# A change to a kernel

A Trainium2 kernel in Tile. Each change is traced through the code before it is run; then its result is given, and at the end why.

## The reference

~~~python
import jax, jax.numpy as jnp
from jax import lax
import numpy as np
D_MODEL = 2048
BATCH = 1
SEQ = 512
DEPTH = 1
CHUNK = 64
N_MIXERS = 2
EPS = 1e-6
SSM_EXPAND = 2
D_INNER = SSM_EXPAND * D_MODEL
SSM_HEADDIM = 64
SSM_HEADS = D_INNER // SSM_HEADDIM
SSM_GROUPS = 8
SSM_HEADS_PER_GROUP = SSM_HEADS // SSM_GROUPS
SSM_STATE = 128
SSM_CONV = 4
SSD_CHUNK = CHUNK
CONV_DIM = D_INNER + 2 * SSM_GROUPS * SSM_STATE
SSM_IN = D_INNER + CONV_DIM + SSM_HEADS
DT_MIN = 1e-3
DT_MAX = 1e-1
POOL_EXPAND = 2
D_POOL = POOL_EXPAND * D_MODEL
POOL_WINDOWS = (2, 4, 8, 16)
POOL_GROUPS = len(POOL_WINDOWS)
POOL_GROUP_DIM = D_POOL // POOL_GROUPS
kernel_name = "hybrid_ssd_multiscale_pool_trunk"
def rmsnorm(x, g):
    xf = x.astype(jnp.float32)
    y = xf * lax.rsqrt(jnp.mean(xf * xf, axis=-1, keepdims=True) + EPS)
    return (y * g.astype(jnp.float32)).astype(x.dtype)
def causal_depthwise_conv(x, w, b):
    k_taps = w.shape[0]
    length = x.shape[1]
    xp = jnp.pad(x, ((0, 0), (k_taps - 1, 0), (0, 0)))
    y = b
    for k in range(k_taps):
        y = y + xp[:, k:k + length] * w[k]
    return y
def ssd_chunked_scan(xdt, a_dt, bm, cm):
    bsz, length, g, r, p = xdt.shape
    n = bm.shape[-1]
    n_chunks = length // SSD_CHUNK
    def to_chunks(t):
        t = t.reshape((bsz, n_chunks, SSD_CHUNK) + t.shape[2:])
        return jnp.moveaxis(t, 1, 0)
    mask = jnp.tril(jnp.ones((SSD_CHUNK, SSD_CHUNK), dtype=bool))[None, :, :, None, None]
    def step(state, inp):
        xc, ac, bc, cc = inp
        cs = jnp.cumsum(ac, axis=1)
        seg = cs[:, :, None] - cs[:, None, :]
        decay = jnp.exp(jnp.where(mask, seg, -jnp.inf))
        cb = jnp.einsum("blgn,bsgn->blsg", cc, bc)
        y_diag = jnp.einsum("blsg,blsgr,bsgrp->blgrp", cb, decay, xc)
        y_off = jnp.einsum("blgn,bgrpn,blgr->blgrp", cc, state, jnp.exp(cs))
        last = cs[:, -1]
        w_in = jnp.exp(last[:, None] - cs)
        new_state = state * jnp.exp(last)[..., None, None] + jnp.einsum(
            "bsgn,bsgr,bsgrp->bgrpn", bc, w_in, xc)
        return new_state, y_diag + y_off
    state0 = jnp.zeros((bsz, g, r, p, n), jnp.float32)
    _, ys = lax.scan(step, state0, (to_chunks(xdt), to_chunks(a_dt), to_chunks(bm), to_chunks(cm)))
    return jnp.moveaxis(ys, 0, 1).reshape(bsz, length, g, r, p)
def ssm_mixer(h, w_in, conv_w, conv_b, dt_bias, a_log, d_skip, norm_g, w_out):
    bsz, length, _ = h.shape
    g, r, p, n = SSM_GROUPS, SSM_HEADS_PER_GROUP, SSM_HEADDIM, SSM_STATE
    proj = h @ w_in
    z = proj[..., :D_INNER]
    xbc = proj[..., D_INNER:D_INNER + CONV_DIM]
    dt = proj[..., D_INNER + CONV_DIM:]
    xbc = jax.nn.silu(causal_depthwise_conv(xbc, conv_w, conv_b)).astype(jnp.float32)
    xs = xbc[..., :D_INNER].reshape(bsz, length, g, r, p)
    bm = xbc[..., D_INNER:D_INNER + g * n].reshape(bsz, length, g, n)
    cm = xbc[..., D_INNER + g * n:].reshape(bsz, length, g, n)
    dt = jax.nn.softplus(dt.astype(jnp.float32) + dt_bias.astype(jnp.float32))
    dt = dt.reshape(bsz, length, g, r)
    a = -jnp.exp(a_log.astype(jnp.float32)).reshape(g, r)
    y = ssd_chunked_scan(xs * dt[..., None], dt * a, bm, cm)
    y = y + d_skip.astype(jnp.float32).reshape(g, r, 1) * xs
    y = y.reshape(bsz, length, D_INNER) * jax.nn.silu(z.astype(jnp.float32))
    y = rmsnorm(y, norm_g)
    return y.astype(h.dtype) @ w_out
def pool_mixer(h, w_in, w_group, scale, w_out):
    bsz, length, _ = h.shape
    proj = h @ w_in
    u = proj[..., :D_POOL].astype(jnp.float32).reshape(bsz, length, POOL_GROUPS, POOL_GROUP_DIM)
    gate = proj[..., D_POOL:].astype(jnp.float32)
    cs = jnp.cumsum(u, axis=1)
    pos = jnp.arange(1, length + 1, dtype=jnp.int32)
    means = []
    for gi, win in enumerate(POOL_WINDOWS):
        c = cs[:, :, gi]
        shifted = jnp.pad(c, ((0, 0), (win, 0), (0, 0)))[:, :length]
        cnt = jnp.minimum(pos, win).astype(jnp.float32)[None, :, None]
        means.append((c - shifted) / cnt)
    mixed = jnp.stack(means, axis=2) - u
    mixed = jnp.einsum("blgc,gcd->blgd", mixed, w_group.astype(jnp.float32))
    mixed = mixed.reshape(bsz, length, D_POOL) * scale.astype(jnp.float32)
    y = mixed * jax.nn.silu(gate)
    return y.astype(h.dtype) @ w_out
def setup_inputs(seed: int = 0) -> dict:
    key = jax.random.key(seed)
    ks = jax.random.split(key, 20)
    n_a = (DEPTH + N_MIXERS - 1) // N_MIXERS
    n_b = DEPTH // N_MIXERS
    f32 = jnp.float32
    x = jax.random.normal(ks[0], (BATCH, SEQ, D_MODEL), f32)
    ln_g = 1.0 + 0.05 * jax.random.normal(ks[1], (DEPTH, D_MODEL), f32)
    final_g = 1.0 + 0.05 * jax.random.normal(ks[2], (D_MODEL,), f32)
    ssm_w_in = jax.random.normal(ks[3], (n_a, D_MODEL, SSM_IN), f32) * D_MODEL ** -0.5
    ssm_conv_w = jax.random.normal(ks[4], (n_a, SSM_CONV, CONV_DIM), f32) * SSM_CONV ** -0.5
    ssm_conv_b = 0.01 * jax.random.normal(ks[5], (n_a, CONV_DIM), f32)
    u_dt = jax.random.uniform(ks[6], (n_a, SSM_HEADS), f32)
    dt0 = jnp.exp(u_dt * (np.log(DT_MAX) - np.log(DT_MIN)) + np.log(DT_MIN))
    ssm_dt_bias = dt0 + jnp.log(-jnp.expm1(-dt0))
    ssm_a_log = jnp.log(jax.random.uniform(ks[7], (n_a, SSM_HEADS), f32, 1.0, 16.0))
    ssm_d = 1.0 + 0.1 * jax.random.normal(ks[8], (n_a, SSM_HEADS), f32)
    ssm_norm_g = 1.0 + 0.05 * jax.random.normal(ks[9], (n_a, D_INNER), f32)
    ssm_w_out = jax.random.normal(ks[10], (n_a, D_INNER, D_MODEL), f32) * D_INNER ** -0.5
    pool_w_in = jax.random.normal(ks[11], (n_b, D_MODEL, 2 * D_POOL), f32) * D_MODEL ** -0.5
    pool_w_group = jax.random.normal(ks[12], (n_b, POOL_GROUPS, POOL_GROUP_DIM, POOL_GROUP_DIM), f32) * POOL_GROUP_DIM ** -0.5
    pool_scale = 1.0 + 0.1 * jax.random.normal(ks[13], (n_b, D_POOL), f32)
    pool_w_out = jax.random.normal(ks[14], (n_b, D_POOL, D_MODEL), f32) * D_POOL ** -0.5
    return {"x": x, "ln_g": ln_g, "final_g": final_g,
            "ssm_w_in": ssm_w_in, "ssm_conv_w": ssm_conv_w, "ssm_conv_b": ssm_conv_b,
            "ssm_dt_bias": ssm_dt_bias, "ssm_a_log": ssm_a_log, "ssm_d": ssm_d,
            "ssm_norm_g": ssm_norm_g, "ssm_w_out": ssm_w_out,
            "pool_w_in": pool_w_in, "pool_w_group": pool_w_group,
            "pool_scale": pool_scale, "pool_w_out": pool_w_out}
def reference(x, ln_g, final_g, ssm_w_in, ssm_conv_w, ssm_conv_b, ssm_dt_bias, ssm_a_log,
              ssm_d, ssm_norm_g, ssm_w_out, pool_w_in, pool_w_group, pool_scale, pool_w_out):
    for i in range(DEPTH):
        j = i // N_MIXERS
        hn = rmsnorm(x, ln_g[i])
        if i % N_MIXERS == 0:
            x = x + ssm_mixer(hn, ssm_w_in[j], ssm_conv_w[j], ssm_conv_b[j], ssm_dt_bias[j],
                              ssm_a_log[j], ssm_d[j], ssm_norm_g[j], ssm_w_out[j])
        else:
            x = x + pool_mixer(hn, pool_w_in[j], pool_w_group[j], pool_scale[j], pool_w_out[j])
    return rmsnorm(x, final_g)
_drawn_inputs = setup_inputs
def setup_inputs(seed=0):
    import zlib
    import numpy as np
    out = dict(_drawn_inputs(seed))
    spreads = {}
    factors = {'ssm_conv_b': 5.767}
    for name, (base, spread) in spreads.items():
        noise = np.random.default_rng([zlib.crc32(name.encode()), seed]).standard_normal(out[name].shape)
        drawn = base * np.exp(spread * noise) if base else spread * noise
        out[name] = __import__('jax').numpy.asarray(drawn.astype(out[name].dtype))
    for name, factor in factors.items():
        out[name] = (out[name] * factor).astype(out[name].dtype)
    return out
~~~

## The kernel

This version passes the check below.

~~~python
from contextlib import ExitStack
import numpy as np
import concourse.bass as bass
import concourse.tile as tile
from concourse import mybir
from concourse._compat import with_exitstack
from concourse.masks import make_identity
F32 = mybir.dt.float32
F32R = mybir.dt.float32r
AF = mybir.ActivationFunctionType
ALU = mybir.AluOpType
MANUAL = {mybir.EngineType.PE, mybir.EngineType.SP}
P = 128
L = 512
DM = 2048
KT = DM // P
DI = 4096
G = 8
H = 64
HD = 64
NC = L // P
UPG = 4
NU = G * UPG
EPS = 1e-6
@with_exitstack
def mamba_layer(ctx: ExitStack, tc: tile.TileContext, d: dict, out: bass.AP):
    nc = tc.nc
    V, S, T, Q = nc.vector, nc.scalar, nc.tensor, nc.gpsimd
    sl = slice(None)
    ctx.enter_context(tc.manual_schedule(engines=MANUAL))
    const = ctx.enter_context(tc.tile_pool(name="const", bufs=1))
    wp = ctx.enter_context(tc.tile_pool(name="wp", bufs=3))
    yp0 = ctx.enter_context(tc.tile_pool(name="yp0", bufs=2))
    dram = ctx.enter_context(tc.tile_pool(name="dram", bufs=1, space=bass.MemoryType.DRAM))
    def psum(name, bufs):
        return tc.tile_pool(name=name, bufs=bufs, space=bass.MemoryType.PSUM)
    ps_mm = ctx.enter_context(psum("ps_mm", 2))
    ph1 = ExitStack()
    sp = ph1.enter_context(tc.tile_pool(name="ssd", bufs=1))
    phx = ExitStack()
    xp = phx.enter_context(tc.tile_pool(name="xhat", bufs=1, side="right"))
    ps_tr = ph1.enter_context(psum("ps_tr", 2))
    ps_yd = ph1.enter_context(psum("ps_yd", 1))
    ps_yo = ph1.enter_context(psum("ps_yo", 1))
    ps_st = ph1.enter_context(psum("ps_st", 1))
    lng = const.tile([P, KT], F32, name="lng")
    S.dma_start(lng, d["lng"])
    one = const.tile([P, 1], F32, name="one")
    V.memset(one, 1.0)
    S.activation(one, one, AF.Identity)
    par = const.tile([P, 48 * 5 + 2 * NU], F32, name="par")
    convw = par[:, 0:192].rearrange("p (t k) -> p t k", k=4)
    convb = par[:, 192:240]
    dskip = par[:, 240:240 + NU]
    ng = par[:, 240 + NU:240 + 2 * NU]
    dab = const.tile([P, 2 * H], F32, name="dab")
    dtb, expa = dab[:, 0:H], dab[:, H:2 * H]
    def load_piece(src, shape, parts=1):
        raw = wp.tile(shape, F32, name="raw", bufs=2)
        n = shape[1] // parts
        for i in range(parts):
            nc.sync.dma_start(raw[:, i * n:(i + 1) * n, :], src[:, i * n:(i + 1) * n, :])
        return raw
    def split_piece(raw, shape, parts=1):
        hi = wp.tile(shape, F32R, name="hi")
        lo = wp.tile(shape, F32R, name="lo")
        n = shape[1] // parts
        for i in range(parts):
            c = slice(i * n, (i + 1) * n)
            S.copy(out=hi[:, c, :], in_=raw[:, c, :])
            V.tensor_tensor(out=lo[:, c, :], in0=raw[:, c, :], in1=hi[:, c, :], op=ALU.subtract)
        return hi, lo
    def rsqrt_small(dst, ssq, pool, n, width, tag, bufs=1):
        v = pool.tile([P, width], F32, name=f"{tag}_v", bufs=bufs)
        V.tensor_scalar(out=v, in0=ssq, scalar1=1.0 / n, scalar2=EPS, op0=ALU.mult, op1=ALU.add)
        r = pool.tile([P, width], F32, name=f"{tag}_r", bufs=bufs)
        S.activation(r, v, AF.Sqrt)
        V.reciprocal(r, r)
        t = pool.tile([P, width], F32, name=f"{tag}_t", bufs=bufs)
        V.tensor_tensor(out=t, in0=r, in1=r, op=ALU.mult)
        V.tensor_tensor(out=t, in0=t, in1=v, op=ALU.mult)
        V.tensor_scalar(out=t, in0=t, scalar1=-0.5, scalar2=1.5, op0=ALU.mult, op1=ALU.add)
        V.tensor_tensor(out=dst, in0=r, in1=t, op=ALU.mult)
    yscr = [dram.tile([P, UPG, L], F32, name=f"yscr{g}") for g in range(G)]
    cscr = dram.tile([H, L], F32, name="cscr")
    escr = dram.tile([H, 2 * P], F32, name="escr")
    seq = [("B", 0), ("C", 0)]
    for u in range(NU):
        if u % UPG == UPG - 1 and u + 1 < NU:
            seq += [("B", (u + 1) // UPG), ("C", (u + 1) // UPG)]
        seq += [("x", u), ("z", u)]
    tile_of = {"z": 0, "x": 32, "B": 64, "C": 72}
    at = {s: i for i, s in enumerate(seq)}
    WSH = [P, 8, P]
    OSH = [P, 2, L]
    NP = 2 * len(seq)
    pieces = {}
    def w_src(n):
        kind, i = seq[n // 2]
        return d["wi"][tile_of[kind] + i, :, (n % 2) * 8:(n % 2) * 8 + 8, :]
    def get_piece(n):
        if n in pieces:
            return
        if n < NP:
            pieces[n] = split_piece(load_piece(w_src(n), WSH), WSH)
        else:
            kb, s, k2 = (n - NP) // 8, (n - NP) // 2 % 4, n % 2
            if kb < G - 1:
                pieces[n] = split_piece(load_piece(d["wo"][kb, s, :, 2 * k2:2 * k2 + 2, :], OSH), OSH)
    xh = [xp.tile([P, L], F32R, name=f"xh{k}") for k in range(KT)]
    xl = [xp.tile([P, L], F32R, name=f"xl{k}") for k in range(KT)]
    xr2 = [sp.tile([P, L + 3], F32, name=f"xr{i}") for i in range(2)]
    xbuf = [("csb", 2, 0), ("csb", 2, 0), ("m", 1, 0), ("msh", 1, 0), ("msl", 1, 0)]
    def load_x(k2):
        name, bufs, _ = xbuf[k2 % 5]
        raw = sp.tile([P, 2, L], F32, name=name, bufs=bufs)
        n = 2 if k2 else 1
        for j in range(0, 2, n):
            nc.sync.dma_start(raw[:, j:j + n, :], d["xT"][:, 2 * k2 + j:2 * k2 + j + n, :])
        return raw
    def split_x(k2, raw):
        for j in range(2):
            k = 2 * k2 + j
            S.activation(xh[k], raw[:, j, :], AF.Identity, scale=lng[:, k:k + 1])
            V.scalar_tensor_tensor(out=xl[k], in0=raw[:, j, :], scalar=lng[:, k:k + 1],
                                   in1=xh[k].bitcast(F32), op0=ALU.mult, op1=ALU.subtract)
    sx = const.tile([P, L], F32, name="sx")
    def square_x(k2, raw):
        S.activation(raw, raw, AF.Square)
        for j in range(2):
            if k2 + j == 0:
                V.tensor_copy(out=sx, in_=raw[:, 0, :])
            else:
                V.tensor_tensor(out=sx, in0=sx, in1=raw[:, j, :], op=ALU.add)
    def mm_k(ps, w, k8, k):
        hi, lo = w
        T.matmul(ps, hi[:, k8, :], xh[k], start=k == 0, stop=False)
        T.matmul(ps, hi[:, k8, :], xl[k], start=False, stop=False)
        T.matmul(ps, lo[:, k8, :], xh[k], start=False, stop=k == KT - 1)
    ps_bc = ps_yd.tile([P, 2, L], F32, name="yd")
    w0, raws, xraw = {}, {}, {}
    def bc_raw(t, half):
        raws[t, half] = wp.tile(WSH, F32, name="raw", bufs=2)
        w0[t, half] = (wp.tile(WSH, F32R, name="hi"), wp.tile(WSH, F32R, name="lo"))
    def bc_load(t, half, c):
        nc.sync.dma_start(raws[t, half][:, c, :], w_src(2 * t + half)[:, c, :])
    def bc_split(t, half, c):
        raw, (hi, lo) = raws[t, half], w0[t, half]
        S.copy(out=hi[:, c, :], in_=raw[:, c, :])
        V.tensor_tensor(out=lo[:, c, :], in0=raw[:, c, :], in1=hi[:, c, :], op=ALU.subtract)
    q0, q1 = slice(0, 4), slice(4, 8)
    for t in range(2):
        bc_raw(t, 0)
    bc_load(0, 0, q0)
    xraw[0] = load_x(0)
    bc_load(1, 0, q0)
    xraw[1] = load_x(1)
    bc_load(0, 0, q1)
    bc_load(1, 0, q1)
    xraw[2] = load_x(2)
    for k in range(KT):
        if k == 0:
            bc_split(0, 0, q0)
            split_x(0, xraw[0])
            bc_split(1, 0, q0)
        elif k % 2 == 0:
            split_x(k // 2, xraw[k // 2])
        if k % 2 == 0:
            square_x(k // 2, xraw.pop(k // 2))
        if k == 2:
            for t in range(2):
                bc_split(t, 0, q1)
            xraw[3] = load_x(3)
        if k == 4:
            for t in range(2):
                bc_raw(t, 1)
                bc_load(t, 1, sl)
                if t == 0:
                    xraw[4] = load_x(4)
            xraw[5] = load_x(5)
        if k == 6:
            for t in range(2):
                bc_split(t, 1, q0)
            xraw[6] = load_x(6)
            xraw[7] = load_x(7)
        if k == 8:
            for t in range(2):
                bc_split(t, 1, q1)
        if k == 10:
            nc.sync.dma_start(par, d["par"])
            get_piece(4)
            nc.sync.dma_start(dab, d["dab"].partition_broadcast(P))
        if k == 12:
            get_piece(5)
        for t in range(2):
            mm_k(ps_bc[:, t, :], w0[t, k // 8], k % 8, k)
    ident = const.tile([P, P], F32, name="ident")
    make_identity(nc, ident)
    mask = const.tile([P, 3, P], F32, name="mask")
    Q.memset(mask, 1.0)
    for i in (0, 2):
        Q.affine_select(out=mask[:, i, :], in_=mask[:, i, :], compare_op=ALU.is_ge, fill=0.0, base=0,
                        pattern=[[1, P]], channel_multiplier=-1)
    tri = mask[:, 0, :]
    ones = const.tile([P, P], F32, name="ones")
    Q.memset(ones, 1.0)
    for x in xr2:
        Q.memset(x[:, 0:3], 0.0)
    rtok = const.tile([P, NC], F32, name="rtok")
    rbc = const.tile([P, L], F32, name="rbc")
    def x_norm():
        pssq = ps_tr.tile([P, L], F32, name="tr")
        for c in range(NC):
            T.matmul(pssq[:, c:c + 1], sx[:, c * P:(c + 1) * P], ones[:, 0:1], start=True, stop=True)
        rsqrt_small(rtok, pssq[:, 0:NC], const, DM, NC, "rx")
        diag = sp.tile([P, NC, P], F32, name="xs", bufs=2)
        for c in range(NC):
            V.tensor_scalar(out=diag[:, c, :], in0=ident, scalar1=rtok[:, c:c + 1], scalar2=None, op0=ALU.mult)
        def rest():
            prb = ps_tr.tile([P, L], F32, name="tr")
            for c in range(NC):
                T.matmul(prb[:, c * P:(c + 1) * P], ones, diag[:, c, :], start=True, stop=True)
            V.tensor_copy(out=rbc, in_=prb)
        return rest
    dt = const.tile([P, NC, H], F32, name="dt")
    cs = const.tile([P, NC, H], F32, name="cs")
    wl = const.tile([P, NC, H], F32, name="wl")
    win = const.tile([P, 2, H], F32, name="win")
    dts = {}
    def dt_load():
        wd = load_piece(d["wdt"], [P, KT, HD])
        wa = [sp.tile([P, KT // 2, P], F32R, name=n) for n in ("msh", "msl")]
        for i in range(2):
            c = slice(i * 8, i * 8 + 8)
            S.copy(out=wa[i][:, :, 0:H], in_=wd[:, c, :])
            V.tensor_tensor(out=wa[i][:, :, H:P], in0=wd[:, c, :], in1=wa[i][:, :, 0:H], op=ALU.subtract)
        dts["w"] = wa
    def dt_mm():
        ps = ps_tr.tile([P, L], F32, name="tr")
        for k in range(KT):
            w = dts["w"][k // 8][:, k % 8, :]
            T.matmul(ps, w, xh[k], start=k == 0, stop=False)
            T.matmul(ps, w, xl[k], start=False, stop=k == KT - 1)
        dr = sp.tile([P, L], F32, name="xs", bufs=2)
        V.tensor_tensor(out=dr, in0=ps, in1=rbc, op=ALU.mult)
        dts["r"] = dr
    def dt_softplus():
        pt = ps_tr.tile([P, NC, P], F32, name="tr")
        for c in range(NC):
            T.transpose(pt[:, c, :], dts["r"][:, c * P:(c + 1) * P], ident)
        t0 = sp.tile([P, NC, H], F32, name="z", bufs=2)
        t1 = sp.tile([P, NC, H], F32, name="y", bufs=2)
        t2 = sp.tile([P, NC, H], F32, name="z", bufs=2)
        V.tensor_tensor(out=t0, in0=pt[:, :, 0:H], in1=dtb.unsqueeze(1).to_broadcast([P, NC, H]), op=ALU.add)
        V.tensor_tensor(out=t0, in0=pt[:, :, H:P], in1=t0, op=ALU.add)
        V.scalar_tensor_tensor(out=t1, in0=t0, scalar=-1.0, in1=t0, op0=ALU.mult, op1=ALU.max)
        S.activation(t1, t1, AF.Exp, scale=-1.0)
        V.tensor_scalar(out=t2, in0=t1, scalar1=2.0, scalar2=None, op0=ALU.add)
        V.reciprocal(t2, t2)
        V.tensor_tensor(out=t1, in0=t1, in1=t2, op=ALU.mult)
        V.tensor_tensor(out=t2, in0=t1, in1=t1, op=ALU.mult)
        q = sp.tile([P, NC, H], F32, name="y", bufs=2)
        V.tensor_scalar(out=q, in0=t2, scalar1=1.0 / 17, scalar2=None, op0=ALU.mult)
        for n in (15, 13, 11, 9, 7, 5, 3):
            V.scalar_tensor_tensor(out=q, in0=q, scalar=1.0 / n, in1=t2, op0=ALU.add, op1=ALU.mult)
        V.scalar_tensor_tensor(out=q, in0=q, scalar=1.0, in1=t1, op0=ALU.add, op1=ALU.mult)
        V.tensor_scalar(out=t0, in0=t0, scalar1=0.0, scalar2=None, op0=ALU.max)
        V.scalar_tensor_tensor(out=dt, in0=q, scalar=2.0, in1=t0, op0=ALU.mult, op1=ALU.add)
        S.activation(expa, expa, AF.Exp)
        V.scalar_tensor_tensor(out=t1, in0=dt, scalar=-1.0, in1=expa.unsqueeze(1).to_broadcast([P, NC, H]),
                               op0=ALU.mult, op1=ALU.mult)
        dts["a"] = t1
    def dt_sums():
        pc = ps_tr.tile([P, NC, H], F32, name="tr")
        T.matmul(pc, tri, dts["a"], start=True, stop=True)
        V.tensor_copy(out=cs, in_=pc)
        pl = ps_tr.tile([P, NC, H], F32, name="tr")
        T.matmul(pl, ones, dts["a"], start=True, stop=True)
        V.tensor_tensor(out=wl, in0=pl, in1=cs, op=ALU.subtract)
        V.tensor_tensor(out=win[:, 0, :], in0=pl[:, 1, :], in1=wl[:, 0, :], op=ALU.add)
        V.tensor_copy(out=win[:, 1, :], in_=wl[:, 1, :])
        S.activation(win, win, AF.Exp)
    def dt_spread():
        pct = ps_tr.tile([H, NC, P], F32, name="tr")
        for c in range(NC):
            T.transpose(pct[:, c, :], cs[:, c, :], ident)
        cst = sp.tile([H, NC, P], F32, name="z", bufs=2)
        V.tensor_copy(out=cst, in_=pct)
        nc.sync.dma_start(cscr, cst.rearrange("h c l -> h (c l)"))
        ec = sp.tile([H, 2, P], F32, name="y", bufs=2)
        S.activation(ec[:, 0, :], cst[:, 2, :], AF.Exp)
        S.activation(ec[:, 1, :], cst[:, 3, :], AF.Exp, bias=cst[:, 2, P - 1:P])
        nc.sync.dma_start(escr, ec.rearrange("h c l -> h (c l)"))
    nconv = [0]
    def conv_silu(ps, t, name, bufs):
        xr = xr2[nconv[0] % 2]
        nconv[0] += 1
        V.tensor_tensor(out=xr[:, 3:L + 3], in0=ps, in1=rbc, op=ALU.mult)
        ca = sp.tile([P, L], F32, name=name, bufs=bufs)
        V.tensor_scalar(out=ca, in0=xr[:, 3:L + 3], scalar1=convw[:, t, 3:4], scalar2=convb[:, t:t + 1],
                        op0=ALU.mult, op1=ALU.add)
        for k in range(3):
            V.scalar_tensor_tensor(out=ca, in0=xr[:, k:k + L], scalar=convw[:, t, k:k + 1], in1=ca,
                                   op0=ALU.mult, op1=ALU.add)
        S.activation(ca, ca, AF.Silu)
        return ca
    def split(src, shape, name, bufs=1):
        hi = sp.tile(shape, F32R, name=name + "h", bufs=bufs)
        lo = sp.tile(shape, F32R, name=name + "l", bufs=bufs)
        S.copy(out=hi, in_=src)
        V.tensor_tensor(out=lo, in0=src, in1=hi, op=ALU.subtract)
        return hi, lo
    def mm3(o, a, b, sa, sb):
        T.matmul(o, a[0][sa], b[0][sb], start=True, stop=False)
        T.matmul(o, a[0][sa], b[1][sb], start=False, stop=False)
        T.matmul(o, a[1][sa], b[0][sb], start=False, stop=True)
    gr = [dict() for _ in range(G)]
    un = [dict() for _ in range(NU)]
    def g_b(g, ps):
        gr[g]["Bs"] = conv_silu(ps, 32 + g, "bc", 2)
        gr[g]["B"] = split(gr[g]["Bs"], [P, L], "bs")
    def g_bt(g):
        pbt = ps_tr.tile([P, 2, P], F32, name="tr")
        for c in range(2):
            T.transpose(pbt[:, c, :], gr[g]["Bs"][:, c * P:(c + 1) * P], ident)
        gr[g]["Bt"] = split(pbt, [P, 2, P], "bt", 2)
    def g_c(g, ps):
        gr[g]["C"] = split(conv_silu(ps, 40 + g, "bc", 2), [P, L], "cst", 2)
    def g_cb(g):
        cbm = sp.tile([P, 2, 3, P], F32, name="cbm")
        for i in range(2):
            pcb = ps_tr.tile([P, 3, P], F32, name="tr")
            s0 = slice(i * 2 * P, i * 2 * P + P)
            s1 = slice(i * 2 * P + P, (i + 1) * 2 * P)
            l2 = slice(i * 2 * P, (i + 1) * 2 * P)
            mm3(pcb[:, 0:2, :], gr[g]["B"], gr[g]["C"], (sl, s0), (sl, l2))
            mm3(pcb[:, 2, :], gr[g]["B"], gr[g]["C"], (sl, s1), (sl, s1))
            V.tensor_tensor(out=cbm[:, i], in0=pcb, in1=mask, op=ALU.mult)
        gr[g]["cbm"] = cbm
    def u_load(u):
        csb = sp.tile([P, 2, L], F32, name="csb", bufs=2)
        nc.sync.dma_start(csb, cscr[2 * u:2 * u + 2, :].partition_broadcast(P))
        ecs = sp.tile([P, 2 * P], F32, name="ecs", bufs=3)
        for hh in range(2):
            nc.sync.dma_start(ecs[hh * HD:hh * HD + HD, :], escr[2 * u + hh, :].partition_broadcast(HD))
        un[u]["csb"], un[u]["ecs"] = csb, ecs
    def u_decay(u):
        csb, h0, cbm = un[u]["csb"], 2 * u, gr[u // UPG]["cbm"]
        m = sp.tile([P, 2, 6 * P], F32, name="m")
        ma = m[:, :, 0:4 * P].rearrange("p c (h l) -> p c h l", h=2)
        mb = m[:, :, 4 * P:6 * P].rearrange("p c (h l) -> p c h l", h=2)
        for i in range(2):
            for hh in range(2):
                h = h0 + hh
                la = csb[:, hh, i * 2 * P:i * 2 * P + P]
                lb = csb[:, hh, i * 2 * P + P:(i + 1) * 2 * P]
                V.tensor_scalar(out=ma[:, i, hh, 0:P], in0=la, scalar1=cs[:, 2 * i, h:h + 1], scalar2=0.0,
                                op0=ALU.subtract, op1=ALU.min)
                V.tensor_scalar(out=ma[:, i, hh, P:2 * P], in0=lb, scalar1=wl[:, 2 * i, h:h + 1], scalar2=0.0,
                                op0=ALU.add, op1=ALU.min)
                V.tensor_scalar(out=mb[:, i, hh, :], in0=lb, scalar1=cs[:, 2 * i + 1, h:h + 1], scalar2=0.0,
                                op0=ALU.subtract, op1=ALU.min)
        S.activation(m, m, AF.Exp)
        for i in range(2):
            V.tensor_tensor(out=ma[:, i], in0=ma[:, i], op=ALU.mult,
                            in1=cbm[:, i, 0:2, :].rearrange("p b l -> p (b l)").unsqueeze(1).to_broadcast([P, 2, 2 * P]))
            V.tensor_tensor(out=mb[:, i], in0=mb[:, i], op=ALU.mult,
                            in1=cbm[:, i, 2, :].unsqueeze(1).to_broadcast([P, 2, P]))
        un[u]["ms"] = split(m, [P, 2, 6 * P], "ms")
    def u_x(u, ps):
        un[u]["xs"] = conv_silu(ps, u, "xs", 2)
    def u_xt(u):
        xs, h0 = un[u]["xs"], 2 * u
        pt = ps_tr.tile([P, NC, 2, HD], F32, name="tr")
        for c in range(NC):
            T.transpose(pt[:, c], xs[:, c * P:(c + 1) * P], ident)
        xd = sp.tile([P, NC, 2, HD], F32, name="xd")
        V.tensor_tensor(out=xd, in0=pt, in1=dt[:, :, h0:h0 + 2].unsqueeze(3).to_broadcast([P, NC, 2, HD]),
                        op=ALU.mult)
        xw = sp.tile([P, 2, 2, HD], F32, name="xw")
        V.tensor_tensor(out=xw, in0=xd[:, 0:2],
                        in1=win[:, :, h0:h0 + 2].unsqueeze(3).to_broadcast([P, 2, 2, HD]), op=ALU.mult)
        un[u]["xws"] = split(xw, [P, 2, 2, HD], "xws")
        un[u]["xdt"] = split(xd, [P, NC, 2, HD], "xdt")
    def u_state(u):
        pst = ps_st.tile([P, 2 * HD], F32, name="st")
        Bt, xw = gr[u // UPG]["Bt"], un[u]["xws"]
        terms = [(Bt[0], xw[0]), (Bt[0], xw[1]), (Bt[1], xw[0])]
        for c in range(2):
            for i, (a, b) in enumerate(terms):
                T.matmul(pst, a[:, c, :], b[:, c].rearrange("p h d -> p (h d)"), start=c + i == 0, stop=c + i == 3)
        un[u]["sts"] = split(pst, [P, 2 * HD], "sts")
    def u_yd(u, i):
        if i == 0:
            un[u]["pyd"] = ps_yd.tile([P, 2, 2, 2 * P], F32, name="yd")
        pyd, xs = un[u]["pyd"], un[u]["xs"]
        x, m = un[u]["xdt"], un[u]["ms"]
        terms = [(x[0], m[0]), (x[0], m[1]), (x[1], m[0])]
        for j, (a, b) in enumerate(terms):
            T.matmul(pyd[:, i].rearrange("p h l -> p (h l)"), a[:, 2 * i].rearrange("p h d -> p (h d)"),
                     b[:, i, 0:4 * P], start=j == 0, stop=False)
        for j, (a, b) in enumerate(terms):
            T.matmul(pyd[:, i, :, P:2 * P], a[:, 2 * i + 1].rearrange("p h d -> p (h d)"),
                     b[:, i, 4 * P:6 * P].rearrange("p (h l) -> p h l", h=2), start=False, stop=j == 2)
        if i == 1:
            y = sp.tile([P, L], F32, name="y", bufs=2)
            for hh in range(2):
                r = slice(hh * HD, hh * HD + HD)
                V.scalar_tensor_tensor(out=y[r].rearrange("p (c l) -> p c l", c=2),
                                       in0=xs[r].rearrange("p (c l) -> p c l", c=2),
                                       scalar=dskip[r, u:u + 1], in1=pyd[r, :, hh, :],
                                       op0=ALU.mult, op1=ALU.add)
            un[u]["y"] = y
    def u_z(u, ps):
        z = sp.tile([P, L], F32, name="z", bufs=2)
        V.tensor_tensor(out=z, in0=ps, in1=rbc, op=ALU.mult)
        S.activation(z, z, AF.Silu)
        un[u]["z"] = z
    def u_yo(u):
        y, ecs = un[u]["y"], un[u]["ecs"]
        pyo = ps_yo.tile([P, 2 * P], F32, name="yo")
        mm3(pyo, un[u]["sts"], gr[u // UPG]["C"], (sl,), (sl, slice(2 * P, L)))
        V.tensor_tensor(out=ecs, in0=pyo, in1=ecs, op=ALU.mult)
        V.tensor_tensor(out=y[:, 2 * P:L], in0=y[:, 2 * P:L], in1=ecs, op=ALU.add)
        V.tensor_tensor(out=y, in0=y, in1=un[u]["z"], op=ALU.mult)
        nc.sync.dma_start(yscr[u // UPG][:, u % UPG, :], y)
        sq = sp.tile([P, L], F32, name="z", bufs=2)
        if u == 0:
            S.activation(sx, y, AF.Square)
        else:
            S.activation(sq, y, AF.Square)
            V.tensor_tensor(out=sx, in0=sx, in1=sq, op=ALU.add)
    ev = {}
    def add(step, f, *a):
        ev.setdefault(step, []).append((f, a))
    for g in range(G):
        b = at["B", g] * KT
        if g:
            add(b + 25, g_bt, g)
            add(b + 52, g_cb, g)
    for u in range(NU):
        b = at["x", u] * KT
        if u > 1:
            add(b - 14, u_load, u)
            add(b + (5 if u > 2 else 14), u_decay, u)
            add(b + 25, u_xt, u)
            add(b + 33, u_state, u)
            add(b + 34, u_yd, u, 0)
            add(b + 36, u_yd, u, 1)
            add(b + 42, u_yo, u)
        elif u == 1:
            add(b + 13, u_load, u)
            add(b + 25, u_xt, u)
            add(b + 31, u_decay, u)
            add(b + 33, u_state, u)
            add(b + 44, u_yd, u, 0)
            add(b + 45, u_yd, u, 1)
            add(b + 48, u_yo, u)
        else:
            add(b + 45, u_xt, u)
            add(b + 52, u_decay, u)
            add(b + 53, u_state, u)
            add(b + 61, u_yd, u, 0)
            add(b + 62, u_yd, u, 1)
            add(b + 66, u_yo, u)
    def run(step):
        for f, a in ev.pop(step, ()):
            f(*a)
    def finish(n, ps):
        kind, i = seq[n]
        {"B": g_b, "C": g_c, "x": u_x, "z": u_z}[kind](i, ps)
    def load_y(kb, pool):
        yh, yl = [], []
        for k2 in range(2):
            yr = pool.tile([P, 2, L], F32, name="yr", bufs=1)
            nc.sync.dma_start(yr, yscr[kb][:, 2 * k2:2 * k2 + 2, :])
            h = pool.tile([P, 2, L], F32R, name="yh", bufs=2)
            lo = pool.tile([P, 2, L], F32R, name="yl", bufs=2)
            for j in range(2):
                kk = kb * 4 + k2 * 2 + j
                S.activation(h[:, j, :], yr[:, j, :], AF.Identity, scale=ng[:, kk:kk + 1])
                V.scalar_tensor_tensor(out=lo[:, j, :], in0=yr[:, j, :], scalar=ng[:, kk:kk + 1],
                                       in1=h[:, j, :].bitcast(F32), op0=ALU.mult, op1=ALU.subtract)
                yh.append(h[:, j, :])
                yl.append(lo[:, j, :])
        return yh, yl
    ys = {}
    def first_y():
        ys[0] = load_y(0, yp0)
    add(len(seq) * KT - 60, first_y)
    b0 = 2 * KT
    st = {}
    def norm_a():
        st["rest"] = x_norm()
    def norm_b():
        st["rest"]()
        finish(0, ps_bc[:, 0, :])
        finish(1, ps_bc[:, 1, :])
    add(b0 + 3, dt_load)
    add(b0 + 5, norm_a)
    add(b0 + 14, norm_b)
    add(b0 + 16, dt_mm)
    add(b0 + 17, g_bt, 0)
    add(b0 + 20, dt_softplus)
    add(b0 + 24, g_cb, 0)
    add(b0 + 42, dt_sums)
    add(b0 + 44, dt_spread)
    add(b0 + 44, u_load, 0)
    for n in range(2, len(seq)):
        ps = None
        for k in range(KT):
            if k % 8 == 0:
                get_piece(2 * n + k // 8 + 2)
            run(n * KT + k)
            if ps is None:
                ps = ps_mm.tile([P, L], F32, name="mm")
            mm_k(ps, pieces[2 * n + k // 8], k % 8, k)
            if k % 8 == 7:
                del pieces[2 * n + k // 8]
        finish(n, ps)
    phx.close()
    op = ctx.enter_context(tc.tile_pool(name="op", bufs=1, side="right"))
    acc = [op.tile([P, DM], F32, name=f"acc{t}") for t in range(NC)]
    step = len(seq) * KT
    def mm_o(ps, y, w, t):
        tt = slice(t * P, (t + 1) * P)
        for k in range(4):
            hi, lo = w[k // 2]
            hi, lo = hi[:, k % 2, :], lo[:, k % 2, :]
            T.matmul(ps, y[0][k][:, tt], hi, start=k == 0, stop=False)
            T.matmul(ps, y[0][k][:, tt], lo, start=False, stop=False)
            T.matmul(ps, y[1][k][:, tt], hi, start=False, stop=k == 3)
    def y_norm():
        pssq = ps_tr.tile([P, L], F32, name="tr")
        for c in range(NC):
            T.matmul(pssq[:, c:c + 1], sx[:, c * P:(c + 1) * P], ones[:, 0:1], start=True, stop=True)
        rsqrt_small(ry, pssq[:, 0:NC], const, DI, NC, "ry")
    ry = const.tile([P, NC], F32, name="ry")
    ps_o = ps_mm
    add(max(ev) + 8, y_norm)
    wlast = []
    def last_piece(i):
        s, k2 = i // 2, i % 2
        raw = load_piece(d["wo"][G - 1, s, :, 2 * k2:2 * k2 + 2, :], OSH)
        hi = fp.tile(OSH, F32R, name=f"hi{i}")
        lo = fp.tile(OSH, F32R, name=f"lo{i}")
        S.copy(out=hi, in_=raw)
        V.tensor_tensor(out=lo, in0=raw, in1=hi, op=ALU.subtract)
        wlast.append((hi, lo))
    for kb in range(G - 1):
        for s in range(4):
            n0 = NP + (kb * 4 + s) * 2
            for t in range(NC):
                if t % 2 == 0:
                    get_piece(n0 + 2 + t // 2)
                if kb > 2 and s % 2 and t == 1:
                    last_piece(2 * (kb - 3) + s // 2)
                if s == 1 and t == 0:
                    ys[kb + 1] = load_y(kb + 1, yp0 if kb % 2 else op)
                for k in range(4):
                    run(step)
                    step += 1
                c = slice(s * L, (s + 1) * L)
                a = acc[t][:, c]
                if kb == 1:
                    xt = fp.tile([P, L], F32, name="xt", bufs=3)
                    nc.sync.dma_start(xt, d["x"][t * P:(t + 1) * P, c])
                    V.scalar_tensor_tensor(out=a, in0=a, scalar=ry[:, t:t + 1], in1=xt, op0=ALU.mult, op1=ALU.add)
                ps = ps_o.tile([P, L], F32, name="mm")
                mm_o(ps, ys[kb], (pieces[n0], pieces[n0 + 1]), t)
                if kb == 0:
                    S.copy(out=a, in_=ps)
                else:
                    V.scalar_tensor_tensor(out=a, in0=ps, scalar=ry[:, t:t + 1], in1=a, op0=ALU.mult, op1=ALU.add)
            del pieces[n0], pieces[n0 + 1]
        if kb == 0:
            assert not ev
            ph1.close()
            ps_o = ctx.enter_context(psum("ps_o", 6))
            fp = ctx.enter_context(tc.tile_pool(name="fp", bufs=1))
            fg = fp.tile([P, DM], F32, name="fg")
            nc.sync.dma_start(fg, d["fg"].partition_broadcast(P))
    kb = G - 1
    for t in range(NC):
        ss = fp.tile([P, 4], F32, name="ss", bufs=2)
        xg = op.tile([P, DM], F32, name="xg")
        for s in range(4):
            ps = ps_o.tile([P, L], F32, name="mm")
            mm_o(ps, ys[kb], wlast[2 * s:2 * s + 2], t)
            a = acc[t][:, s * L:(s + 1) * L]
            V.scalar_tensor_tensor(out=a, in0=ps, scalar=ry[:, t:t + 1], in1=a, op0=ALU.mult, op1=ALU.add)
            sq = fp.tile([P, L], F32, name="sq", bufs=2)
            S.activation(sq, a, AF.Square, accum_out=ss[:, s:s + 1])
            V.tensor_tensor(out=xg[:, s * L:(s + 1) * L], in0=a, in1=fg[:, s * L:(s + 1) * L], op=ALU.mult)
        s1 = fp.tile([P, 1], F32, name="s1", bufs=2)
        V.tensor_reduce(out=s1, in_=ss, axis=mybir.AxisListType.X, op=ALU.add)
        ro = fp.tile([P, 1], F32, name="ro", bufs=2)
        rsqrt_small(ro, s1, fp, DM, 1, "ro", 2)
        for i in range(2):
            c = slice(i * (DM // 2), (i + 1) * (DM // 2))
            if i == 0:
                V.tensor_scalar(out=xg[:, c], in0=xg[:, c], scalar1=ro, scalar2=None, op0=ALU.mult)
            else:
                S.activation(xg[:, c], xg[:, c], AF.Identity, scale=ro)
            (nc.sync, nc.scalar)[i].dma_start(out[t * P:(t + 1) * P, c], xg[:, c])
def layout(x, ln_g, final_g, w_in, conv_w, conv_b, dt_bias, a_log, dsk, norm_g, w_out):
    c = np.ascontiguousarray
    w = w_in[0]
    return {
        "x": c(x[0]),
        "xT": c(x[0].T.reshape(KT, P, L).transpose(1, 0, 2)),
        "lng": c(ln_g[0].reshape(KT, P).T),
        "fg": c(final_g),
        "wi": c(w[:, :10240].reshape(KT, P, 80, P).transpose(2, 1, 0, 3)),
        "wdt": c(w[:, 10240:].reshape(KT, P, H).transpose(1, 0, 2)),
        "par": c(np.concatenate([conv_w[0].reshape(4, 48, P).transpose(2, 1, 0).reshape(P, 192),
                                 conv_b[0].reshape(48, P).T, np.repeat(dsk[0], HD).reshape(NU, P).T,
                                 norm_g[0].reshape(NU, P).T], axis=1)),
        "dab": c(np.concatenate([dt_bias[0], a_log[0]])),
        "wo": c(w_out[0].reshape(G, 4, P, 4, L).transpose(0, 3, 2, 1, 4)),
    }
def kernel(x, ln_g, final_g, ssm_w_in, ssm_conv_w, ssm_conv_b, ssm_dt_bias, ssm_a_log, ssm_d,
           ssm_norm_g, ssm_w_out, **unused):
    import concourse.bacc as bacc
    from concourse.bass_utils import run_bass_kernel_spmd
    arrays = layout(*[np.asarray(a) for a in (x, ln_g, final_g, ssm_w_in, ssm_conv_w, ssm_conv_b,
                                              ssm_dt_bias, ssm_a_log, ssm_d, ssm_norm_g, ssm_w_out)])
    nc = bacc.Bacc("TRN2", target_bir_lowering=False, num_devices=1)
    d = {n: nc.dram_tensor(f"in_{n}", a.shape, mybir.dt.from_np(a.dtype), kind="ExternalInput").ap()
         for n, a in arrays.items()}
    out = nc.dram_tensor("out", (L, DM), F32, kind="ExternalOutput").ap()
    with tile.TileContext(nc) as tc:
        mamba_layer(tc, d, out)
    r = run_bass_kernel_spmd(nc, [{f"in_{n}": a for n, a in arrays.items()}], core_ids=[0])
    return r.results[0]["out"].reshape(1, L, DM)
~~~

## The check

Each version is built for the chip and then run in the instruction-level simulator with its race detector on. The run must end, and the outputs must be finite and agree with the reference within bounds. A version can fail by a data race, a semaphore race, a deadlock, NaN or inf, wrong values, a read of memory that it has not written, or a refusal by the build. The simulator fills memory that was never written with NaN and refuses most reads of bytes that still belong to an earlier tile. Tile gives a tile its slot at its first write; tiles of one tag take their slots in the order in which the code first writes them, while other ready work may be reordered; a deadlock over slots is found when the kernel is built.

## Change 1, to the kernel above

~~~diff
--- before.py
+++ after.py
@@ -61,9 +61,10 @@
         for i in range(parts):
             nc.sync.dma_start(raw[:, i * n:(i + 1) * n, :], src[:, i * n:(i + 1) * n, :])
         return raw
-    def split_piece(raw, shape, parts=1):
-        hi = wp.tile(shape, F32R, name="hi")
-        lo = wp.tile(shape, F32R, name="lo")
+    def split_piece(raw, shape, parts=1, pool=None):
+        pool = pool or wp
+        hi = pool.tile(shape, F32R, name="hi")
+        lo = pool.tile(shape, F32R, name="lo")
         n = shape[1] // parts
         for i in range(parts):
             c = slice(i * n, (i + 1) * n)
@@ -106,7 +107,8 @@
         else:
             kb, s, k2 = (n - NP) // 8, (n - NP) // 2 % 4, n % 2
             if kb < G - 1:
-                pieces[n] = split_piece(load_piece(d["wo"][kb, s, :, 2 * k2:2 * k2 + 2, :], OSH), OSH)
+                pieces[n] = split_piece(load_piece(d["wo"][kb, s, :, 2 * k2:2 * k2 + 2, :], OSH), OSH, 1,
+                                        op if n % 4 == 3 else wp)
     xh = [xp.tile([P, L], F32R, name=f"xh{k}") for k in range(KT)]
     xl = [xp.tile([P, L], F32R, name=f"xl{k}") for k in range(KT)]
     xr2 = [sp.tile([P, L + 3], F32, name=f"xr{i}") for i in range(2)]
@@ -125,13 +127,20 @@
             V.scalar_tensor_tensor(out=xl[k], in0=raw[:, j, :], scalar=lng[:, k:k + 1],
                                    in1=xh[k].bitcast(F32), op0=ALU.mult, op1=ALU.subtract)
     sx = const.tile([P, L], F32, name="sx")
+    sqs = []
+    sqbuf = [(n, 2) for n in ("xs", "bc", "y", "z", "csth", "cstl") for _ in range(2)] + \
+        [(n, 1) for n in ("xd", "xdth", "xdtl", "bsh")]
     def square_x(k2, raw):
-        S.activation(raw, raw, AF.Square)
         for j in range(2):
-            if k2 + j == 0:
-                V.tensor_copy(out=sx, in_=raw[:, 0, :])
-            else:
-                V.tensor_tensor(out=sx, in0=sx, in1=raw[:, j, :], op=ALU.add)
+            name, bufs = sqbuf[2 * k2 + j]
+            sq = sp.tile([P, L], F32, name=name, bufs=bufs)
+            S.activation(sq, raw[:, j, :], AF.Square)
+            sqs.append(sq)
+    def add_x(k):
+        if k == 0:
+            V.tensor_tensor(out=sx, in0=sqs[0], in1=sqs[1], op=ALU.add)
+        elif k > 1:
+            V.tensor_tensor(out=sx, in0=sx, in1=sqs[k], op=ALU.add)
     def mm_k(ps, w, k8, k):
         hi, lo = w
         T.matmul(ps, hi[:, k8, :], xh[k], start=k == 0, stop=False)
@@ -141,7 +150,8 @@
     w0, raws, xraw = {}, {}, {}
     def bc_raw(t, half):
         raws[t, half] = wp.tile(WSH, F32, name="raw", bufs=2)
-        w0[t, half] = (wp.tile(WSH, F32R, name="hi"), wp.tile(WSH, F32R, name="lo"))
+        pool, a, b = (yp0, "yh", "yl") if t and half else (wp, "hi", "lo")
+        w0[t, half] = (pool.tile(WSH, F32R, name=a), pool.tile(WSH, F32R, name=b))
     def bc_load(t, half, c):
         nc.sync.dma_start(raws[t, half][:, c, :], w_src(2 * t + half)[:, c, :])
     def bc_split(t, half, c):
@@ -213,7 +223,7 @@
         for c in range(NC):
             T.matmul(pssq[:, c:c + 1], sx[:, c * P:(c + 1) * P], ones[:, 0:1], start=True, stop=True)
         rsqrt_small(rtok, pssq[:, 0:NC], const, DM, NC, "rx")
-        diag = sp.tile([P, NC, P], F32, name="xs", bufs=2)
+        diag = sp.tile([P, NC, P], F32, name="z", bufs=2)
         for c in range(NC):
             V.tensor_scalar(out=diag[:, c, :], in0=ident, scalar1=rtok[:, c:c + 1], scalar2=None, op0=ALU.mult)
         def rest():
@@ -241,7 +251,7 @@
             w = dts["w"][k // 8][:, k % 8, :]
             T.matmul(ps, w, xh[k], start=k == 0, stop=False)
             T.matmul(ps, w, xl[k], start=False, stop=k == KT - 1)
-        dr = sp.tile([P, L], F32, name="xs", bufs=2)
+        dr = sp.tile([P, L], F32, name="y", bufs=2)
         V.tensor_tensor(out=dr, in0=ps, in1=rbc, op=ALU.mult)
         dts["r"] = dr
     def dt_softplus():
@@ -284,7 +294,7 @@
         pct = ps_tr.tile([H, NC, P], F32, name="tr")
         for c in range(NC):
             T.transpose(pct[:, c, :], cs[:, c, :], ident)
-        cst = sp.tile([H, NC, P], F32, name="z", bufs=2)
+        cst = sp.tile([H, NC, P], F32, name="xd")
         V.tensor_copy(out=cst, in_=pct)
         nc.sync.dma_start(cscr, cst.rearrange("h c l -> h (c l)"))
         ec = sp.tile([H, 2, P], F32, name="y", bufs=2)
@@ -424,7 +434,7 @@
         V.tensor_tensor(out=y[:, 2 * P:L], in0=y[:, 2 * P:L], in1=ecs, op=ALU.add)
         V.tensor_tensor(out=y, in0=y, in1=un[u]["z"], op=ALU.mult)
         nc.sync.dma_start(yscr[u // UPG][:, u % UPG, :], y)
-        sq = sp.tile([P, L], F32, name="z", bufs=2)
+        sq = un[u]["z"]
         if u == 0:
             S.activation(sx, y, AF.Square)
         else:
@@ -436,33 +446,15 @@
     for g in range(G):
         b = at["B", g] * KT
         if g:
-            add(b + 25, g_bt, g)
+            add(b + (25 if g > 1 else 30), g_bt, g)
             add(b + 52, g_cb, g)
     for u in range(NU):
         b = at["x", u] * KT
-        if u > 1:
-            add(b - 14, u_load, u)
-            add(b + (5 if u > 2 else 14), u_decay, u)
-            add(b + 25, u_xt, u)
-            add(b + 33, u_state, u)
-            add(b + 34, u_yd, u, 0)
-            add(b + 36, u_yd, u, 1)
-            add(b + 42, u_yo, u)
-        elif u == 1:
-            add(b + 13, u_load, u)
-            add(b + 25, u_xt, u)
-            add(b + 31, u_decay, u)
-            add(b + 33, u_state, u)
-            add(b + 44, u_yd, u, 0)
-            add(b + 45, u_yd, u, 1)
-            add(b + 48, u_yo, u)
-        else:
-            add(b + 45, u_xt, u)
-            add(b + 52, u_decay, u)
-            add(b + 53, u_state, u)
-            add(b + 61, u_yd, u, 0)
-            add(b + 62, u_yd, u, 1)
-            add(b + 66, u_yo, u)
+        w = [-14, 7, 27, 34, 36, 37, 43]
+        if u < 4:
+            w = [[57, 62, 54, 68, 78, 79, 82], [26, 50, 49, 58, 74, 75, 78], [2, 44, 45, 52, 62, 63, 66], [-14, 7, 29, 36, 37, 38, 45]][u]
+        for o, f in zip(w, (u_load, u_decay, u_xt, u_state, lambda u: u_yd(u, 0), lambda u: u_yd(u, 1), u_yo)):
+            add(b + o, f, u)
     def run(step):
         for f, a in ev.pop(step, ()):
             f(*a)
@@ -487,7 +479,7 @@
     ys = {}
     def first_y():
         ys[0] = load_y(0, yp0)
-    add(len(seq) * KT - 60, first_y)
+    add(len(seq) * KT - 56, first_y)
     b0 = 2 * KT
     st = {}
     def norm_a():
@@ -496,16 +488,18 @@
         st["rest"]()
         finish(0, ps_bc[:, 0, :])
         finish(1, ps_bc[:, 1, :])
+        finish(2, st["x0"])
+    for k in range(KT):
+        add(b0 + k // 2, add_x, k)
     add(b0 + 3, dt_load)
-    add(b0 + 5, norm_a)
-    add(b0 + 14, norm_b)
+    add(b0 + 10, norm_a)
+    add(b0 + 16, norm_b)
     add(b0 + 16, dt_mm)
-    add(b0 + 17, g_bt, 0)
-    add(b0 + 20, dt_softplus)
-    add(b0 + 24, g_cb, 0)
-    add(b0 + 42, dt_sums)
-    add(b0 + 44, dt_spread)
-    add(b0 + 44, u_load, 0)
+    add(b0 + 30, g_bt, 0)
+    add(b0 + 26, dt_softplus)
+    add(b0 + 37, g_cb, 0)
+    add(b0 + 53, dt_sums)
+    add(b0 + 56, dt_spread)
     for n in range(2, len(seq)):
         ps = None
         for k in range(KT):
@@ -517,8 +511,12 @@
             mm_k(ps, pieces[2 * n + k // 8], k % 8, k)
             if k % 8 == 7:
                 del pieces[2 * n + k // 8]
-        finish(n, ps)
+        if n == 2:
+            st["x0"] = ps
+        else:
+            finish(n, ps)
     phx.close()
+    assert NP + 3 not in pieces
     op = ctx.enter_context(tc.tile_pool(name="op", bufs=1, side="right"))
     acc = [op.tile([P, DM], F32, name=f"acc{t}") for t in range(NC)]
     step = len(seq) * KT
@@ -542,8 +540,8 @@
     def last_piece(i):
         s, k2 = i // 2, i % 2
         raw = load_piece(d["wo"][G - 1, s, :, 2 * k2:2 * k2 + 2, :], OSH)
-        hi = fp.tile(OSH, F32R, name=f"hi{i}")
-        lo = fp.tile(OSH, F32R, name=f"lo{i}")
+        hi = fp.tile(OSH, F32R, name=f"hi{i}") if i < 7 else op.tile(OSH, F32R, name="hi")
+        lo = fp.tile(OSH, F32R, name=f"lo{i}") if i < 7 else op.tile(OSH, F32R, name="lo")
         S.copy(out=hi, in_=raw)
         V.tensor_tensor(out=lo, in0=raw, in1=hi, op=ALU.subtract)
         wlast.append((hi, lo))
@@ -553,8 +551,8 @@
             for t in range(NC):
                 if t % 2 == 0:
                     get_piece(n0 + 2 + t // 2)
-                if kb > 2 and s % 2 and t == 1:
-                    last_piece(2 * (kb - 3) + s // 2)
+                if kb > 2 and s % 2 and t == 1 and len(wlast) < 7:
+                    last_piece(len(wlast))
                 if s == 1 and t == 0:
                     ys[kb + 1] = load_y(kb + 1, yp0 if kb % 2 else op)
                 for k in range(4):
@@ -562,7 +560,7 @@
                     step += 1
                 c = slice(s * L, (s + 1) * L)
                 a = acc[t][:, c]
-                if kb == 1:
+                if kb == 1 + t:
                     xt = fp.tile([P, L], F32, name="xt", bufs=3)
                     nc.sync.dma_start(xt, d["x"][t * P:(t + 1) * P, c])
                     V.scalar_tensor_tensor(out=a, in0=a, scalar=ry[:, t:t + 1], in1=xt, op0=ALU.mult, op1=ALU.add)
@@ -581,9 +579,10 @@
             fg = fp.tile([P, DM], F32, name="fg")
             nc.sync.dma_start(fg, d["fg"].partition_broadcast(P))
     kb = G - 1
+    last_piece(7)
     for t in range(NC):
         ss = fp.tile([P, 4], F32, name="ss", bufs=2)
-        xg = op.tile([P, DM], F32, name="xg")
+        xg = acc[t - 1] if t else fp.tile([P, DM], F32, name="xg")
         for s in range(4):
             ps = ps_o.tile([P, L], F32, name="mm")
             mm_o(ps, ys[kb], wlast[2 * s:2 * s + 2], t)
@@ -596,13 +595,14 @@
         V.tensor_reduce(out=s1, in_=ss, axis=mybir.AxisListType.X, op=ALU.add)
         ro = fp.tile([P, 1], F32, name="ro", bufs=2)
         rsqrt_small(ro, s1, fp, DM, 1, "ro", 2)
-        for i in range(2):
-            c = slice(i * (DM // 2), (i + 1) * (DM // 2))
-            if i == 0:
+        n = 2 if t < NC - 1 else 4
+        for i in range(n):
+            c = slice(i * (DM // n), (i + 1) * (DM // n))
+            if i < n - 1:
                 V.tensor_scalar(out=xg[:, c], in0=xg[:, c], scalar1=ro, scalar2=None, op0=ALU.mult)
             else:
                 S.activation(xg[:, c], xg[:, c], AF.Identity, scale=ro)
-            (nc.sync, nc.scalar)[i].dma_start(out[t * P:(t + 1) * P, c], xg[:, c])
+            (nc.sync, nc.scalar)[i // (n - 1)].dma_start(out[t * P:(t + 1) * P, c], xg[:, c])
 def layout(x, ln_g, final_g, w_in, conv_w, conv_b, dt_bias, a_log, dsk, norm_g, w_out):
     c = np.ascontiguousarray
     w = w_in[0]
~~~

### Trace

1. The hunks, in order.
 - `split_piece` takes a `pool`.
 - `get_piece` puts output pieces with `n % 4 == 3` in pool `op`, tags hi/lo.
 - `square_x` writes sixteen [P,512] tiles under SSD tags (xs, bc, y, z, csth, cstl, xd, xdth, xdtl, bsh); `add_x` sums them into `sx`.
 - `bc_raw` puts tile (1,1) in `yp0` tags yh/yl.
 - `diag` moves to z, `dr` to y, `cst` to xd.
 - `sq` in `u_yo` becomes the unit's own z tile.
 - The event table is rewritten, with new offsets for units 0 to 3.
 - `first_y`, the norm events and the dt events move; `finish(2)` is deferred to `norm_b`.
 - `last_piece(7)` moves into `op` after the loop.
 - The residual add is gated by `kb == 1 + t`.
 - `xg` reuses `acc[t - 1]`; the last token block is stored in four parts.

2. Pieces. Is `op` read before it is bound? During the last projection `get_piece` reaches at most 160 and 161 (NP = 160), with remainders 0 and 1, so the conditional picks `wp` without evaluating `op`; 163 is first asked for at kb=0, s=0, t=2, after `op` opens. Slots for an even s: 160 and 161 are live, 162 takes the third `wp` slot, and 163 the single `op` slot. At odd s, 162 and 163 are live, and 164 and 165 take the slots of 160 and 161, whose matmuls precede. The next 167 follows the last read of 163. No slot cycle.

3. Preamble tiles. (1,1) is in `yp0`, 8×128×4 = 4096 bytes, the same as yh's [2,512]. `wp` then holds (0,0), (1,0), (0,1); piece 4 at k=10 takes (0,0), last read at k=7, and piece 5 takes (1,0). Piece 6 comes at step 32, after (0,1) is done. Each tile is written by `bc_split` before its matmuls at k≥8. This closes.

4. Squares. `add_x(k)` runs at 32 + k//2, so the last read is at step 39; `x_norm` reads `sx` at 42. The first new user of a tag is `diag` (z) at 42, then xs, bc, y, csth, cstl and bsh at 48, and xd, xdth and xdtl at 86. Every square has been read by then. The first add covers squares 0 and 1, and `elif k > 1` covers 2 to 15, so all sixteen are counted once.

5. Event steps by hand. x0 starts at 32, x1 at 64, x2 at 96, B1 at 128, x3 at 160, x4 at 192.
 - Unit 0: xt 86, load 89, decay 94, state 100, yd 110 and 111, yo 114.
 - Unit 1: load 90, xt 113, decay 114, state 122, yd 138 and 139, yo 142.
 - Unit 2: load 98, decay 140, xt 141, state 148, yd 158 and 159, yo 162.
 - Unit 3: load 146, decay 167, xt 189, state 196, yd 197 and 198, yo 205.
 - dt chain: softplus 58, sums 85, spread 88. Group 0: bt 62, cb 69.
 Producers come first: `win` at 85 before xt 86, cscr and escr at 88 before load 89, `cbm` at 69 before decay 94.

6. Could a slot be wanted before its last reader is issued?
 - xs: x2 finishes after step 111, where `run(111)` has already issued unit 0's yd.
 - xd: unit 0 at 86, cst at 88, unit 1 at 113.
 - xdt: 86, 113, 141, 189, against reads ending 111, 139, 159.
 - ms: 94, 114, 140, 167, against the same reads.
 - y: dr, t1, q, then ec at 88, after t1's last read at 85; unit 0's y at 111.
 - z: t0 and t2 end in 58; z0 at 63, z1 at 95, z2 at 127, after yo 114.
 - cbm: the second is at 180, after unit 3's decay at 167.
 - csb: unit 2 at 98 after decay 94, unit 3 at 146 after 114. ecs, three slots: unit 3 at 146 after yo 114.
 In steady state decay at b+7 follows the previous yd at b+5. No cycle is found.

7. Deferred x0. `st["x0"]` is set after step 47; `norm_b` at 48 makes `rbc`, then runs `finish(2)`. `ps_mm` has two slots: x0 holds one, z0 the other, and x1 wants one at 64. `ps_bc` is read at 48 and its banks return at 110. Bounded.

8. `sq = un[u]["z"]`: the product of y and z reads z before Square overwrites it, an ordinary tracked hazard within one tile. At u=0 Square goes straight into `sx`, whose earlier contents were consumed at 42.

9. The residual gate. The question is whether `a` still holds only unscaled data when the add runs. At kb=0: `S.copy(out=a, in_=ps)`, so a = p0. For any other kb the unchanged line is `V.scalar_tensor_tensor(out=a, in0=ps, scalar=ry[:, t:t + 1], in1=a, ...)`, so each later term is added already scaled by ry.
 - t=0: at kb=1, a = ry·p0 + x, then + ry·p1. Correct.
 - t=1: at kb=1 the gate is false (1 ≠ 2), so a = p0 + ry·p1. At kb=2 `in0=a, scalar=ry` gives ry·p0 + ry²·p1 + x. The p1 term is scaled twice.
 - t=3: the gate opens at kb=4, after p1, p2 and p3 were added scaled; all three end with ry².
 Nothing later undoes it: the remaining kb only add.

10. Could ry be near 1? `rsqrt_small(ry, ..., DI, ...)` gives 1/rms of y. y multiplies a scan-plus-skip value by silu(z); z and the conv inputs have about unit variance, and a silu of unit noise has rms near 0.6, so y is likely well below 1 and ry is perhaps 2 to 4. One of eight terms for token block 1, two for block 2 and three for block 3 are multiplied by such a factor again. The branch has about the size of x, so the final norm does not hide it. Values stay finite.

11. Tail, briefly. Seven `last_piece` calls occur in kb 3 to 6, and the eighth follows piece 215's last read. `xg = acc[t-1]` is written after that block's reads ended. With n=4, `i // 3` picks queues 0,0,0,1 over 512-column parts, all covered. Space: 8 KiB leaves `op` as xg and returns as hi/lo, and `fp` swaps likewise.

12. Slots, pools and events held wherever traced. The residual gate is arithmetic, independent of schedule, and certain for token rows 128 to 511. The forecast is finite outputs that disagree with the reference.

Verdict before the run: it gives wrong values (chance of passing: 4 in 100).

### Result

The version gave wrong values.

~~~text
output 0 (1, 512, 2048): relative error 1.805e-01 (under 2e-2 is asked for); farthest at (0, 167, 983): 1.0027341842651367 for -0.5234033465385437
~~~

## Trying a fix

Step 9 found it: under `kb == 1 + t`, earlier terms get ry twice. The farthest element, row 167, lies in token block t=1, whose p1 is so scaled; the relative error 1.805e-01 covers the whole output. Sums must stay unscaled until the gate.

~~~diff
--- before.py
+++ after.py
@@ -569,4 +569,6 @@
                 if kb == 0:
                     S.copy(out=a, in_=ps)
+                elif kb <= t:
+                    V.tensor_tensor(out=a, in0=ps, in1=a, op=ALU.add)
                 else:
                     V.scalar_tensor_tensor(out=a, in0=ps, scalar=ry[:, t:t + 1], in1=a, op0=ALU.mult, op1=ALU.add)
~~~

Block t now sums p0 to pt unscaled, the gate at kb = t + 1 multiplies that sum by ry once and adds x, and later terms arrive scaled. Block 3 opens at kb=4, inside the loop. The added branch replaces one Vector instruction by another with the same operands less ry, so no tile or slot changes. The first run reached its comparison, which leaves only a small chance of a second numeric fault. Chance of passing: 95 in 100.

The patched version passed the check.

The pass confirms the patched sum within the check's bounds; the patched version was not run on a chip. The patch cures the fault, adds no wait beyond the data's own, and keeps the staggered gate and the rest of the change. Setting the gate back to `kb == 1` would also mend the sum, but give up the stagger. "earlier terms get ry twice" is too wide: p0 gets it once.

## Why change 1 failed

Multiplying a running sum by `ry` in place is right only if every term already in it is raw and every later term comes scaled. The rule comes from the code alone. In the kernel before the change, `if kb == 1:` protected these lines: only the raw kb=0 term stood in `a`. A chip running the failing version's instructions would compute the same wrong sum; not run there.

The trace in hindsight. The forecast before the first run was right, by the right cause: step 9 decided it. Step 10's factor of perhaps 2 to 4 is a guess; the result shows only that the effect is large enough, 1.805e-01 against 2e-2.

Step 1's "the norm events and the dt events move" is too wide: `dt_load` stays at `b0 + 3` and `dt_mm` at `b0 + 16`; only `dt_softplus`, `dt_sums` and `dt_spread` move among the dt events. Its "new offsets for units 0 to 3" is too narrow: the steady list for the later units changes as well, for instance `u_decay` from `b + 5` to `b + 7`. Neither slip bears on the verdict.

The patched version keeps the slot, tag and event changes and passes, so the doubts of steps 2 to 8 and 11 are settled for the check.

To carry over. When a step that rescales an accumulator in place is moved within a loop, check for each index that every term added before it is still unscaled and every term added after it comes already scaled.
